# A change to a kernel

A Trainium2 kernel in Tile. Each change is traced through the code before it is run; then its result is given, and at the end why.

## The inputs

From the reference program:

~~~python
D_MODEL = 1024
BATCH = 1
SEQ = 512
DEPTH = 1
GRID_W = 64
HEAD_DIM = 64
NA_HEADS = 8
NA_KH_MAX = 8
NA_KW = 16
NA_QBLK = 16
NA_BAND = 2 * NA_KW
NA_W = NA_HEADS * HEAD_DIM
GQA_HEADS = 8
GQA_KV_HEADS = 2
GQA_QBLK = 128
ROPE_THETA = 10000.0
GQA_Q_W = GQA_HEADS * HEAD_DIM
GQA_KV_W = GQA_KV_HEADS * HEAD_DIM
MEM_TOKENS = 256
MEM_HEADS = 4
MEM_HEAD_DIM = 128
MEM_W = MEM_HEADS * MEM_HEAD_DIM
N_BRANCH = 3
BRANCH_WIDTH = 512
GATE_W = N_BRANCH * D_MODEL
IN_W = 3 * NA_W + GQA_Q_W + 2 * GQA_KV_W + MEM_W + GATE_W
N_EXPERTS = 16
EC_CAPACITY_FACTOR = 2
D_FF_EXPERT = 1024
LN_EPS = 1e-5
RMS_EPS = 1e-6
DN_ALPHA = (2 * DEPTH) ** 0.25
DN_BETA = (8 * DEPTH) ** -0.25
NEG_INF = -1e30
kernel_name = "hybrid_natten_gqa_mem_ec_moe_deepnorm"
_drawn_inputs = setup_inputs
def setup_inputs(seed: int = 0) -> dict:
    key = jax.random.key(seed)
    ks = jax.random.split(key, 20)
    def nrm(k, shape, scale):
        return jax.random.normal(k, shape, jnp.float32) * scale
    return {
        "x": nrm(ks[0], (BATCH, SEQ, D_MODEL), 1.0),
        "mem": nrm(ks[1], (BATCH, MEM_TOKENS, D_MODEL), 1.0),
        "w_in": nrm(ks[2], (DEPTH, D_MODEL, IN_W), D_MODEL ** -0.5),
        "b_gate": nrm(ks[3], (DEPTH, GATE_W), 0.1),
        "na_rpb": nrm(ks[4], (DEPTH, NA_HEADS, 2 * NA_KH_MAX - 1, 2 * NA_KW - 1), 0.05),
        "gqa_q_gain": 1.0 + nrm(ks[5], (DEPTH, HEAD_DIM), 0.1),
        "gqa_k_gain": 1.0 + nrm(ks[6], (DEPTH, HEAD_DIM), 0.1),
        "w_mem_kv": nrm(ks[7], (DEPTH, D_MODEL, 2 * MEM_W), D_MODEL ** -0.5),
        "w_branch": nrm(ks[8], (DEPTH, N_BRANCH, BRANCH_WIDTH, D_MODEL), BRANCH_WIDTH ** -0.5),
        "w_out": nrm(ks[9], (DEPTH, D_MODEL, D_MODEL), D_MODEL ** -0.5 * DN_BETA),
        "ln1_g": 1.0 + nrm(ks[10], (DEPTH, D_MODEL), 0.1),
        "ln1_b": nrm(ks[11], (DEPTH, D_MODEL), 0.02),
        "w_router": nrm(ks[12], (DEPTH, D_MODEL, N_EXPERTS), D_MODEL ** -0.5),
        "w_gate_up": nrm(ks[13], (DEPTH, N_EXPERTS, D_MODEL, 2 * D_FF_EXPERT), D_MODEL ** -0.5),
        "w_down": nrm(ks[14], (DEPTH, N_EXPERTS, D_FF_EXPERT, D_MODEL), D_FF_EXPERT ** -0.5 * DN_BETA),
        "ln2_g": 1.0 + nrm(ks[15], (DEPTH, D_MODEL), 0.1),
        "ln2_b": nrm(ks[16], (DEPTH, D_MODEL), 0.02),
    }
def setup_inputs(seed=0):
    import zlib
    import numpy as np
    out = dict(_drawn_inputs(seed))
    spreads = {}
    factors = {'b_gate': 8.0,
     'na_rpb': 26.693,
     'gqa_q_gain': 8.0,
     'gqa_k_gain': 8.0,
     'ln1_b': 2.799,
     'ln2_b': 2.869}
    for name, (base, spread) in spreads.items():
        noise = np.random.default_rng([zlib.crc32(name.encode()), seed]).standard_normal(out[name].shape)
        drawn = base * np.exp(spread * noise) if base else spread * noise
        out[name] = __import__('jax').numpy.asarray(drawn.astype(out[name].dtype))
    for name, factor in factors.items():
        out[name] = (out[name] * factor).astype(out[name].dtype)
    return out
~~~

## The kernel

This version passes the check below. Parts that the changes do not touch are left out, as marked.

~~~python
import math
from contextlib import ExitStack
import concourse.bass as bass
import concourse.tile as tile
from concourse import mybir
from concourse.masks import make_identity
from concourse._compat import with_exitstack
F32 = mybir.dt.float32
F32R = mybir.dt.float32r
F16 = mybir.dt.float16
I32 = mybir.dt.int32
AF = mybir.ActivationFunctionType
# ... lines 13 to 15 left out
P = 128
D = 1024
S = 512
KD = 8
# ... lines 20 to 28 left out
RING = (("Q2", 2), ("Q1", 2), ("Q5", 2), ("Q7", 2), ("Q4", 2), ("Q3", 2), ("Q6", 2), ("raw", 1), ("Q9", 2), ("VS", 1),
        ("G1", 2), ("M", 2))
# ... lines 31 to 37 left out
def _blocks():
    order = []
    for e in range(NEXP):
# ... lines 41 to 43 left out
        order += [("gu", e, k) for k in range(lead(e), KD)]
    order += [("dn", NEXP - 1, k) for k in range(4)]
    blocks, i, r = [], 0, 0
    while i < len(order):
# ... lines 48 to 56 left out
        if r == 0:
            blocks.insert([t for t, _, _ in blocks].index("raw") + 1, ("X", 0, order[i:i + 1]))
# ... lines 59 to 62 left out
def layer_kernel(ctx: ExitStack, tc: tile.TileContext, xt, xn, first0, wu, bgate, rpb, gains, wrt,
# ... lines 64 to 74 left out
    def R(tag, shape, name, dt=F32, bufs=None):
        return rp.tile(shape, dt, name=name, tag=tag, bufs=bufs)
# ... lines 77 to 81 left out
    def hi_lo(hi, lo, src, ref=None):
        nc.scalar.copy(hi, src)
        hi = hi if ref is None else ref
        nc.vector.tensor_tensor(lo, src, hi.bitcast(F32), op=ALU.subtract)
    def rsqrt(y, v, hv, a):
        nc.vector.tensor_scalar(y.bitcast(I32), v.bitcast(I32), -0.5, RSQRT_SEED, op0=ALU.mult, op1=ALU.add)
        nc.vector.tensor_scalar(hv, v, -0.5, None, op0=ALU.mult)
        for _ in range(3):
            nc.vector.tensor_tensor(a, y, y, op=ALU.mult)
            nc.vector.tensor_tensor(a, a, hv, op=ALU.mult)
            nc.vector.scalar_tensor_tensor(y, a, 1.5, y, op0=ALU.add, op1=ALU.mult)
    def rsqrt_col(var, scale):
        v, hv, y, a = (small([P, 1], n) for n in ("rq_v", "rq_h", "rq_y", "rq_a"))
        nc.gpsimd.tensor_scalar(v, var, scale, LN_EPS, op0=ALU.mult, op1=ALU.add)
        nc.gpsimd.tensor_scalar(hv, v, -0.5, None, op0=ALU.mult)
        nc.gpsimd.tensor_scalar(y.bitcast(I32), v.bitcast(I32), -0.5, RSQRT_SEED, op0=ALU.mult, op1=ALU.add)
        for _ in range(3):
            nc.gpsimd.tensor_scalar(a, y, hv, y, op0=ALU.mult, op1=ALU.mult)
            nc.gpsimd.tensor_scalar(y, a, 1.5, y, op0=ALU.add, op1=ALU.mult)
        return y
    twins = {}
    att = []
    def twin(tag):
        if tag not in twins:
            if tag == "raw":
                t = R("raw", [P, 2, 1024], "raw_twin")
            else:
                if not att:
                    att.append(R("Q7", [P, 4, 1024], "att_twin"))
                t = att[0][:, 0:2] if tag == "P" else att[0][:, 2:4]
            twins[tag] = [t, 0]
        t = twins[tag]
        t[1] += 1
        return t[0][:, (t[1] - 1) % 2]
    los = R("Q9", [P, 4, 1024], "los", F32R)
    NV = 30
    wide_v = []
    def home(i):
        if NV + 2 <= i < NV + 4:
            if not wide_v:
                wide_v.append(R("Q3", [P, 4, 1024], "whl_v", F32R))
            j = 2 * (i - NV - 2)
            return wide_v[0][:, j], wide_v[0][:, j + 1]
        i = (i - 2 * (i >= NV + 4) - NV) % 3
        return los[:, 3] if i == 2 else R("hi", [P, 1024], f"whi{i}", F32R, bufs=2), los[:, i]
    class Stream:
        AHEAD_DMA = 2
        def __init__(self):
            self.nd = 0
            self.ns = 0
            self.used = 0
            self.raw = {}
            self.hl = {}
        def _dma(self):
            i = self.nd
            if 2 <= i < 10:
                if i in (2, 6):
                    self.wide = R("Q4" if i == 2 else "Q5", [P, 4, 1024], f"raw{i}")
                t = self.wide[:, (i - 2) % 4]
            else:
                t = twin("raw")
            nc.sync.dma_start(t, wu[i])
            self.raw[i] = t
            self.nd += 1
            for f in after.pop(i, ()):
                f()
        def _split(self):
            i = self.ns
            if i >= self.nd:
                self._dma()
            raw = self.raw.pop(i)
            if i == N_UNITS - 1:
                both = R("VS", [P, 2, 1024], "wlast", F32R)
                hi, lo = both[:, 0], both[:, 1]
            else:
                hi, lo = home(i)
            hi_lo(hi, lo, raw)
            self.hl[i] = (hi, lo)
            self.ns += 1
        def prefetch(self, n=2):
            while self.ns < min(N_UNITS, self.used + n):
                self._split()
            while self.nd < min(N_UNITS, self.ns + self.AHEAD_DMA):
                self._dma()
        def take(self, n=1):
            while self.ns < self.used + n:
                self._split()
            r = [self.hl.pop(self.used + j) for j in range(n)]
            self.used += n
# ... lines 171 to 186 stand in the diff
    xl = R("G1", [P, KD, S], "xl", F32R)
# ... lines 188 to 211 stand in the diff
    nc.sync.dma_start(csn_t, csn)
    gain_t = consts[:, 256:384].rearrange("p (a d) -> p a d", a=2)
    nc.sync.dma_start(gain_t, bass.AP(tensor=gains.tensor, offset=gains.offset, ap=[[0, P], [64, 2], [1, 64]]))
    nc.gpsimd.tensor_scalar(gain_t[:, 0], gain_t[:, 0], 0.125, None, op0=ALU.mult)
    mask_t = consts[:, 384:480].rearrange("p (a d) -> p a d", a=3)
    nc.sync.dma_start(mask_t, nmask)
    bg_t = consts[:, 480:504]
    nc.sync.dma_start(bg_t, bgate)
    nc.gpsimd.tensor_scalar(bg_t, bg_t, 0.5, None, op0=ALU.mult)
    iota_t = cp.tile([P, CAP], F32, name="iota_t")
    nc.sync.dma_start(iota_t, iota)
    wr_t = cp.tile([P, KD, NEXP], F32, name="wr_t")
    nc.sync.dma_start(wr_t, wrt)
    lnT = cp.tile([P, 5, KD], F32, name="lnT")
    nc.sync.dma_start(lnT[:, :2], lnt)
    gb_s, gb_c, gb_t = (cp.tile([15, n], F32, name="gb_" + k)[:, :1] for k, n in (("s", 1), ("c", 1), ("t", 33)))
    pairs = cp.tile([P, 2, 64], F32, name="pairs")
    gsel = cp.tile([15, 4], F32R, name="gsel")
    nc.vector.tensor_reduce(gb_s, ident[:15, 9:15], axis=AX.X, op=ALU.add)
    nc.vector.tensor_scalar(gb_c, gb_s, -2.0, 1.0, op0=ALU.mult, op1=ALU.add)
    for i, (a, b) in enumerate(((7, 13), (8, 14), (0, 9))):
        nc.vector.tensor_tensor(gsel[:, i:i + 1], ident[:15, a:a + 1], ident[:15, b:b + 1], op=ALU.add)
    nc.vector.tensor_tensor(gb_t, ident[:15, 3:4], ident[:15, 11:12], op=ALU.add)
    nc.vector.tensor_tensor(gsel[:, 2:3], gsel[:, 2:3].bitcast(F32), gb_t, op=ALU.add)
    nc.vector.tensor_tensor(gb_t, ident[:15, 1:2], ident[:15, 10:11], op=ALU.add)
    for i in (4, 12):
        nc.vector.tensor_tensor(gsel[:, 3:4] if i == 12 else gb_t, gb_t, ident[:15, i:i + 1], op=ALU.add)
    gT = cp.tile([P, KD], F32, name="gT")
    nc.gpsimd.tensor_scalar(gT, lnT[:, 0], 1.0 / X_SCALE, None, op0=ALU.mult)
    def t_piece(acc, whi, wlo, rh, rl, nk):
        for k in range(nk):
            w_h, w_l = whi(k), wlo(k)
            nc.tensor.matmul(acc, w_h, rh[:, k], start=(k == 0), stop=False)
            nc.tensor.matmul(acc, w_h, rl[:, k], start=False, stop=False)
            nc.tensor.matmul(acc, w_l, rh[:, k], start=False, stop=(k == nk - 1))
    def t_unit(acc, u, rh, rl, low_last=False):
        h = u[0].rearrange("p (k c) -> p k c", k=KD)
        lo = u[1].rearrange("p (k c) -> p k c", k=KD)
        if low_last:
            for k in range(KD):
                nc.tensor.matmul(acc, h[:, k], rh[:, k], start=(k == 0), stop=False)
                nc.tensor.matmul(acc, h[:, k], rl[:, k], start=False, stop=False)
            for k in range(KD):
                nc.tensor.matmul(acc, lo[:, k], rh[:, k], start=False, stop=(k == KD - 1))
            return
        t_piece(acc, lambda k: h[:, k], lambda k: lo[:, k], rh, rl, KD)
    def n_chunk(acc, us, ah, al, m, hooks={}):
        c = slice(m * P, (m + 1) * P)
        for k in range(KD):
            hooks.get(k, lambda: None)()
            h = us[k // 4][0].rearrange("p (k c) -> p k c", k=4)[:, k % 4]
            lo = us[k // 4][1].rearrange("p (k c) -> p k c", k=4)[:, k % 4]
            nc.tensor.matmul(acc, ah[:, k, c], h, start=(k == 0), stop=False)
            nc.tensor.matmul(acc, ah[:, k, c], lo, start=False, stop=False)
            nc.tensor.matmul(acc, al[:, k, c], h, start=False, stop=(k == KD - 1))
    def wide_part(acc, u, kp, ah, al, m):
        c = slice(m * P, (m + 1) * P)
        h, lo = (x.rearrange("p (k c) -> p k c", k=2) for x in u)
        for k in range(2):
            kk = 2 * kp + k
# ... lines 272 to 290 stand in the diff
        ST["A5"] = zz[:, 0:2]
        ST["A6"] = zz[:, 2:4]
        mk = ST["A5"][:, 0].rearrange("p (h t) -> p h t", h=4)
        mv = ST["A6"][:, 0].rearrange("p (m f) -> p m f", m=2)
        qm = R("Q2", [P, 4, S], "qmT")
        ST.update(mkT=mk, mv=mv, qmT=qm)
        def k_item(h):
# ... lines 298 to 309 stand in the diff
            u, = ws.take()
            ws.prefetch()
            acc = PB("mm", f"qm{h}")
            t_unit(acc, u, xh, xl)
            yield
# ... lines 315 to 333 stand in the diff
    def rope_stages(q, zs, nh, which):
        n = NT * nh
        z = zs.rearrange("p m (h f) -> p (m h) f", f=64)
        sqf, t = ST["rope"]
        sq = sqf[:, :n * 64].rearrange("p (g f) -> p g f", f=64)
        t = t[:, :n * 64]
        zr = ST["zr"][:, q % 2, :n * 64]
        ss = small([P, n], f"ss{n}", bufs=1)
        rs = small([P, n], f"rs{n}", bufs=1)
        def s1():
            nc.scalar.activation(sq, z, AF.Square)
        def s2():
            nc.vector.tensor_reduce(ss, sq, axis=AX.X, op=ALU.add)
            nc.vector.tensor_scalar(ss, ss, 1.0 / 64.0, RMS_EPS, op0=ALU.mult, op1=ALU.add)
            rsqrt(rs, ss, small([P, n], f"sh{n}", bufs=1), small([P, n], f"sa{n}", bufs=1))
        def s3():
            nc.vector.tensor_tensor(z, z, rs[:, :, None].to_broadcast([P, n, 64]), op=ALU.mult)
            nc.vector.tensor_tensor(z, z, gain_t[:, which, None, :].to_broadcast([P, n, 64]), op=ALU.mult)
        def s4():
            z2 = zs.rearrange("p m (h i two) -> p m h i two", i=32, two=2)
            u2 = sqf[:, :n * 64].rearrange("p (m h i two) -> p m h i two", m=NT, i=32, two=2)
            t2 = t.rearrange("p (m h i two) -> p m h i two", m=NT, i=32, two=2)
            d2 = zr.rearrange("p (m h i two) -> p m h i two", m=NT, i=32, two=2)
            cb = csn_t[:, :, 0, None, :].to_broadcast([P, NT, nh, 32])
            sb = csn_t[:, :, 1, None, :].to_broadcast([P, NT, nh, 32])
            for i in range(2):
                nc.gpsimd.tensor_tensor(t2[:, :, :, :, i], z2[:, :, :, :, i], cb, op=ALU.mult)
                nc.gpsimd.tensor_tensor(u2[:, :, :, :, i], z2[:, :, :, :, 1 - i], sb, op=ALU.mult)
            for i, op in enumerate((ALU.subtract, ALU.add)):
                nc.gpsimd.tensor_tensor(d2[:, :, :, :, i], t2[:, :, :, :, i], u2[:, :, :, :, i], op=op)
        def heads_T(pair):
            tp = PB("mm", f"rT{q}{pair}", (P, NT, P))
            zc = zr.rearrange("p (m c) -> p m c", m=NT)
            for m in range(NT):
                nc.tensor.transpose(tp[:, m], zc[:, m, pair * P:(pair + 1) * P], ident)
            return tp.rearrange("p m c -> p (m c)")
        def sk():
            tp = heads_T(0)
            for g in range(2):
                src = tp[g * 64:g * 64 + 64]
                for o in (0, 64):
                    nc.scalar.copy(khh[o:o + 64, g], src)
                for o in (0, 64):
                    nc.vector.tensor_tensor(klo[o:o + 64, g], src, khh[o:o + 64, g].bitcast(F32), op=ALU.subtract)
        def sq_(pair):
            hp = 2 * (q - 1) + pair
            tp = heads_T(pair)
            for h in range(2):
                src = tp[h * 64:h * 64 + 64]
                d = ST["qs"][hp // 2][:, 2 * (hp % 2) + h]
                hb = 64 * (hp // 2)
                lb = 64 - hb
                nc.scalar.copy(d[hb:hb + 64], src)
                nc.vector.tensor_tensor(d[lb:lb + 64], src, d[hb:hb + 64].bitcast(F32), op=ALU.subtract)
        khh, klo = ST["khh"], ST["klo"]
        if which:
            return [s1, s2, s3, s4, sk]
        return [s1, s2, s3, s4, lambda: sq_(0), lambda: sq_(1)]
    def g_gqa():
        kk = R("Q6", [P, 4, S], "kk", F32R)
        qs = R("Q4", [P, 8, S], "qs", F32R)
        ST["b01"] = b01 = R("Q5", [P, 4, 1024], "ropevg")
        b1t = b01[:, 2:4]
        vg = b1t[:, 0, :512].rearrange("p (m f) -> p m f", m=NT)
        ST.update(khh=kk[:, 0:2], klo=kk[:, 2:4], vg=vg, qs=(qs[:, 0:4], qs[:, 4:8]),
                  rope=(vs_t[:, 0], b1t[:, 1]), zr=b01[:, 0:2])
        rope = []
        for q in range(3):
            us = ws.take(2)
            zs = ST["A5" if q % 2 else "A6"][:, 1, :512 if q == 0 else 1024].rearrange("p (m c) -> p m c", m=NT)
            for m in range(NT):
                acc = PB("mm", f"gq{q}{m}")
                n_chunk(acc[:, :256], us, xh, xl, m)
                ws.prefetch(2 if m == NT - 1 else 1)
                yield
                if q == 0:
                    nc.scalar.copy(zs[:, m], acc[:, :P])
                    nc.scalar.copy(vg[:, m], acc[:, P:256])
                else:
                    nc.scalar.copy(zs[:, m], acc[:, :256])
# ... lines 414 to 417 left out
    def g_na_v():
        v = ST["b01"][:, 0:2].rearrange("p a (b f) -> p (a b) f", f=S)
        ST["v_na"] = v
        us = ws.take(4)
        ws.prefetch(0)
        for m in range(NT):
            acc = PB("mm", f"nv{m}")
            for kp in range(4):
                wide_part(acc, us[kp], kp, xh, xl, m)
                if kp == 1 and m:
                    ws.prefetch((0, 1, 1, 2)[m])
                if kp % 2:
                    yield
# ... lines 431 to 435 left out
    def gate_piece(g, j, dst):
        u, = ws.take()
        ws.prefetch()
        acc = PB("mm", f"gate{g}{j}")
        t_unit(acc, u, xh, xl)
        return lambda: nc.scalar.activation(dst, acc, AF.Tanh, bias=bg_t[:, g * 8 + j:g * 8 + j + 1], scale=0.5)
    def proj_piece(u, jj, yh, yl, nm):
        acc = PB("mm", nm)
        h = u[0].rearrange("p (k c) -> p k c", k=4)[:, :, jj * P:(jj + 1) * P]
        lo = u[1].rearrange("p (k c) -> p k c", k=4)[:, :, jj * P:(jj + 1) * P]
        t_piece(acc, lambda k: h[:, k], lambda k: lo[:, k], yh, yl, 4)
        return acc
    def g_branch(g, first, pre=None):
        if first:
            ST["macc"] = R("M", [P, KD, S], "macc")
        macc = ST["macc"]
        for jp in range(4):
            th = []
            for jj in range(2):
# ... lines 455 to 457 left out
                yield
                ev()
            u, = ws.take()
            ws.prefetch()
            for jj in range(2):
                j = 2 * jp + jj
                acc = proj_piece(u, jj, *ST[f"y{g}"], f"pr{g}{j}")
                yield
                if first:
# ... lines 467 to 471 left out
            if pre:
                yield from pre(jp)
    def g_na_qk(hp):
# ... lines 475 to 478 left out
        for i in range(2):
            u, = ws.take()
            ws.prefetch()
            acc = PB("mm", f"nqk{hp}{i}")
            t_unit(acc, u, xh, xl)
            yield
# ... lines 485 to 499 left out
    def g_na_gates():
        sg = R("Q4", [P, KD, S], "sg")
        ST["sg"] = sg
        for j in range(8):
            ev = gate_piece(0, j, sg[:, j])
            yield
# ... lines 506 to 511 left out
    class MemUnit:
# ... lines 513 to 529 left out
        def T(self):
            self.t = PB("T", f"mt{self.hp}{self.m}", (P, 4, P))
            for i in range(4):
                nc.tensor.transpose(self.t[:, i], self.p[:, i // 2, (i % 2) * P:(i % 2 + 1) * P], ident)
# ... lines 534 to 543 left out
        def yev(self):
            yh, yl = ST["y2"]
            d = (slice(None), slice(2 * self.hp, 2 * self.hp + 2), slice(self.m * P, (self.m + 1) * P))
            hi_lo(yh[d], yl[d], self.y)
    class GqaUnit:
# ... lines 549 to 570 left out
        def T(self):
            self.t = []
            for h in range(2):
                t = PB("T", f"gt{self.hp}{self.m}{h}", (P, 4, P))
                for kc in range(4):
                    nc.tensor.transpose(t[:, kc], self.p[:, h, kc * P:(kc + 1) * P], ident)
# ... lines 577 to 588 left out
        def yev(self):
            yh, yl = ST["y1"]
            d = (slice(None), self.hp, slice(self.m * P, (self.m + 1) * P))
            hi_lo(yh[d], yl[d], self.y[:, :P])
# ... lines 593 to 612 left out
    class NaUnit:
# ... lines 614 to 617 left out
        def S(self):
            self.s = [PB("S", f"ns{self.id}{h}", (P, 2, 256)) for h in range(2)]
# ... lines 620 to 644 left out
        def T(self):
            self.t = [PB("T", f"nt{self.id}{h}", (P, 4, P)) for h in range(2)]
            for h in range(2):
                for i in range(2):
                    for kc in range(2):
                        nc.tensor.transpose(self.t[h][:, 2 * i + kc], self.p[:, h, i, kc * P:(kc + 1) * P], ident)
# ... lines 651 to 667 left out
        def yev(self):
            yh, yl = ST["y0"]
            d = (slice(None), self.hp, slice(2 * self.cp2 * P, 2 * (self.cp2 + 1) * P))
            hi_lo(yh[d].rearrange("p (i c) -> p i c", i=2), yl[d].rearrange("p (i c) -> p i c", i=2), self.y[:, :, :P])
    class Attn:
        def __init__(self):
            self.units = []
            self.pipe = [None, None]
        def add(self, us):
            self.units += us
        def step(self):
            u = self.units.pop(0) if self.units else None
            a, b = self.pipe
            if u is None and a is None and b is None:
# ... lines 682 to 702 left out
    def run(gen, every=0.0, delay=0):
        acc = -every * delay
        for _ in gen:
# ... lines 706 to 776 left out
    yg = R("Q2", [P, 8, S], "yg", F32R)
# ... lines 778 to 790 left out
    def between(jp):
        while at.units:
            at.step()
        if jp < 3:
            na_bias(jp + 1)
            yield from g_na_qk(jp + 1)
# ... lines 797 to 809 left out
    def router_scale():
        for i, w in ((1, wb_t), (0, wg_t)):
            nc.vector.tensor_tensor(w, wr_t, lnT[:, i, :, None].to_broadcast([P, KD, NEXP]), op=ALU.mult)
# ... lines 813 to 816 left out
    def router_centre():
        nc.vector.tensor_copy(rb, wps[0][:, NEXP:])
        nc.vector.scalar_tensor_tensor(wg_t, wps[0][:, None, :NEXP].to_broadcast([P, KD, NEXP]), -1.0 / D, wg_t,
# ... lines 820 to 836 left out
    mh = R("G0", [P, KD, S], "mh", F32R)
    ml = R("G1", [P, KD, S], "ml", F32R)
    macc = ST["macc"]
    def g_na_proj():
        late = []
        for jp in range(4):
            u, = ws.take()
            for jj in range(2):
                j = 2 * jp + jj
                acc = proj_piece(u, jj, *ST["y0"], f"pr0{j}")
                yield
# ... lines 848 to 850 left out
                if jj == 0:
                    if late:
                        lo_part(*late.pop(0))
                    ws.prefetch()
# ... lines 855 to 883 left out
    def r_transpose(m, k0, n=4):
# ... lines 885 to 887 left out
        for j in range(n):
            k = k0 + j
            nc.tensor.transpose(tp[:, j], x1(m)[:, k * P:(k + 1) * P], ident)
            XT[m, k] = t[:, j]
        nc.scalar.copy(t, tp)
    def r_logits(m, k0, n=4):
# ... lines 894 to 896 left out
        if k0 == 4:
            nc.tensor.matmul(lg, ident, lgA[:, m], start=True, stop=False)
# ... lines 899 to 932 left out
    def affinity(ms):
# ... lines 934 to 941 left out
        yield
# ... lines 943 to 945 left out
        yield
    def r_back(m):
        ap = PB("Y", f"ap{m}")
        nc.tensor.transpose(ap[:NEXP, :P], aff[:, m], ident)
# ... lines 950 to 966 left out
    def wo_part(acc, m, u, kp, c, n, last):
        h, lo = (x.rearrange("p (k c) -> p k c", k=2) for x in u)
        tok = slice(m * P, (m + 1) * P)
        for k in range(2):
            kk = 2 * kp + k
            nc.tensor.matmul(acc, mh[:, kk, tok], h[:, k, c:c + n], start=(kk == 0), stop=False)
            nc.tensor.matmul(acc, mh[:, kk, tok], lo[:, k, c:c + n], start=False, stop=False)
            nc.tensor.matmul(acc, ml[:, kk, tok], h[:, k, c:c + n], start=False, stop=(kk == KD - 1))
    accs = [PB(("mm", "mm", "mm", "Y")[m], f"wo{m}") for m in range(NT)]
    for kp in range(4):
        u, = ws.take()
        ws.prefetch(2)
        for m in range(NT):
            wo_part(accs[m], m, u, kp, 0, 512, kp == 3)
            if kp == 3:
                wo_evac(m, accs[m], 0, 512, 0)
# ... lines 983 to 986 left out
    us = ws.take(2)
    ws.prefetch(2)
    us += ws.take(2)
    ring.upto(9)
    def w_rest(m, c, n, q, hooks={}):
        acc = PB("S", f"woc{m}{c}")
        for kp in range(4):
            hooks.get(kp, lambda: None)()
            wo_part(acc[:, :n], m, us[kp], kp, c, n, kp == 3)
        wo_evac(m, acc, 512 + c, n, q)
    def rounds(src, lead, dst, back):
        for r in range(8):
# ... lines 999 to 1002 left out
            yield
            if r < 7:
                nc.vector.match_replace(out=win, in_to_replace=t, in_values=win, imm_value=-1.0)
                yield
# ... lines 1007 to 1009 left out
    def all_of(g):
        for _ in g:
# ... lines 1012 to 1014 left out
    def keep_warm(n):
        warm2 = PB("T", "warm2")
        for _ in range(n):
            nc.tensor.matmul(warm2[:, :P], ident, ident, start=True, stop=True)
# ... lines 1019 to 1027 left out
    def sort_first():
        for _ in range(8):
# ... lines 1030 to 1066 left out
    nc.tensor.matmul(thp[:, :NEXP], cut.to_broadcast([NEXP, P]), ident[:NEXP, :NEXP], start=True, stop=True)
# ... lines 1068 to 1075 left out
    for k in range(NT):
        for lo, hi, t in ((0, k, 1), (k + 1, NT, 0)):
            if lo < hi:
                nc.tensor.matmul(cnp[:, lo:hi], tri_t[t], msk[:, k:k + 1].to_broadcast([P, hi - lo, 2, NEXP]),
# ... lines 1080 to 1088 left out
    nc.scalar.copy(id16, ident)
# ... lines 1090 to 1105 left out
    def gather(qd, e0=0, n=4):
# ... lines 1107 to 1112 left out
        for f in range(KD):
# ... lines 1114 to 1124 left out
            yield
# ... lines 1126 to 1145 left out
    def gate_up(e, ks):
        qd, i = divmod(e, 4)
        if ks[0] == 0:
            GU[e] = (PB("S", f"g{e}"), PB("T", f"u{e}"))
        for k in ks:
            w = ring.get("gu", e, k)
            xs = XS[qd][k // 4][:, k % 4, i * CAP:(i + 1) * CAP]
            for b in range(2):
                for hf in range(2):
                    nc.tensor.matmul(GU[e][b][hf * 64:hf * 64 + 64], xs,
                                     w[b][hf] if isinstance(w[b], list) else w[b][:, hf * 512:hf * 512 + 512],
                                     start=(k == 0), stop=(k == KD - 1))
# ... lines 1158 to 1166 left out
    def h_transpose(e):
        h = HT[e]
        if e == NEXP - 1:
            t = HT[e] = homes[0]
            for i, copy in enumerate((nc.scalar.copy, nc.vector.tensor_copy)):
                tp = PB("mm", f"ht{e}{i}", (P, 2, P))
                for c in range(2):
                    nc.tensor.transpose(tp[:, c], h[:, (2 * i + c) * P:(2 * i + c + 1) * P], ident)
# ... lines 1175 to 1177 left out
        for c in range(4):
            nc.tensor.transpose(tp[:, c], h[:, c * P:(c + 1) * P], ident)
# ... lines 1180 to 1183 left out
    def down(e):
# ... lines 1185 to 1197 left out
        if e > 11:
# ... lines 1199 to 1201 left out
            for o in range(2):
                c = slice(o * 512, (o + 1) * 512)
                hi_lo(t[:64, c], t[64:, c], y[o * 64:o * 64 + 64], t[:64, c])
# ... lines 1205 to 1213 left out
        for o in range(2):
            c = slice(o * 512, (o + 1) * 512)
            hi_lo(yh[r, c], yl[r, c], y[o * 64:o * 64 + 64])
# ... lines 1217 to 1243 left out
    def norm_rows():
# ... lines 1245 to 1249 left out
        yield
# ... lines 1251 to 1256 left out
        yield
# ... lines 1258 to 1313 left out
    def own_tables():
        nc.gpsimd.tensor_tensor(pairs[:, 0], ident[:, :64], ident[:, 64:], op=ALU.add)
# ... lines 1316 to 1381 left out
    def own_norm(e, y, t):
# ... lines 1383 to 1389 left out
        yield
# ... lines 1391 to 1448 left out
    for e in range(NEXP):
        if e == 0:
            for ks in ((0, 1), (2, 3, 4), (5, 6, 7)):
                gate_up(0, ks)
                steps(g0, g0, g0)
            all_of(g0)
        elif e < NEXP - 1:
# ... lines 1456 to 1478 left out
            for k in range(lead(e), KD):
# ... lines 1480 to 1492 left out
                elif e == 13 and k == 4:
                    own_links()
                elif e == 13 and k in (5, 7):
                    combine_one(12, k - 5)
                    combine_one(12, k - 4)
                elif e == 14 and k in (3, 5):
                    combine_one(13, k - 3)
                    combine_one(13, k - 2)
                    all_stats(k - 3)
                    all_stats(k - 2)
        else:
            gate_up(e, (0,))
            own_rows(14, range(NT))
            h_transpose(e - 1)
            for m in range(NT):
                all_norm(m)
            gate_up(e, (1,))
            for m in range(NT - 1):
                all_affine(m)
            down(e - 1)
            n14 = own_norm(14, own14[0][:, 0], own14[0][:, 0])
            steps(n14)
            all_affine(3)
            for k in range(2, KD):
                gate_up(e, (k,))
                if k == 3:
                    all_of(n14)
                elif k > 3:
                    own_rows(15, (k - 4,))
        act_h(e)
        if e in (3, 7):
            all_of(gather(e // 4 + 1))
    h_transpose(NEXP - 1)
    down(NEXP - 1)
    all_of(own_norm(15, own[0], own14[0][:, 1]))
    own_out()
def _perm(a):
    return a.reshape(8, 8, 8, -1).swapaxes(0, 1).reshape(512, -1)
def _down_slots(w):
    import numpy as np
    a = w.reshape(NEXP, 4, 2, 128, 1024).swapaxes(2, 3).reshape(NEXP, 4, 128, 2048).copy()
    return a
def _expert_rows(wgu, wdn):
    import numpy as np
    dn = _down_slots(wdn)
    unit = {"gu": lambda e, k: wgu[e, k * P:(k + 1) * P], "dn": lambda e, k: dn[e, k]}
    return np.concatenate([np.stack([unit[t](e, k) for t, e, k in keys], 1).reshape(-1, 2048) for _, _, keys in _blocks()])
def _norm_rows(g1, b1, g2, b2):
    import numpy as np
    r = np.zeros((15, 1024), np.float32)
    for i in (0, 2, 9):
        r[i, 512:] = g2[512:]
    for i in (1, 10):
        r[i, 512:] = b2[512:]
    for i in (3, 5, 11):
        r[i, :512] = g2[:512]
    for i in (4, 6, 12):
        r[i, :512] = b2[:512]
    for i in (7, 13):
        r[i] = g1
    for i in (8, 14):
        r[i] = b1
    return r
def _prep(inp):
    import numpy as np
    f = np.float32
    x = np.asarray(inp["x"])[0]
    xp = _perm(x)
    w_in = np.asarray(inp["w_in"])[0]
    w_mem = np.asarray(inp["w_mem_kv"])[0]
    w_br = np.asarray(inp["w_branch"])[0]
    w_out = np.asarray(inp["w_out"])[0]
    def tu(w, c):
        return w[:, c:c + 128].reshape(8, 128, 128).swapaxes(0, 1).reshape(128, 1024)
    def nu(w, c, h):
        return w[h * 512:(h + 1) * 512, c:c + 256].reshape(4, 128, 256).swapaxes(0, 1).reshape(128, 1024)
    def wide(w, c, kp):
        return w[kp * 256:(kp + 1) * 256, c:c + 512].reshape(2, 128, 512).swapaxes(0, 1).reshape(128, 1024)
    def pu(g, jp):
        return w_br[g][:, jp * 256:(jp + 1) * 256].reshape(4, 128, 256).swapaxes(0, 1).reshape(128, 1024)
# ... lines 1573 to 1579 stand in the diff
    units += [wide(w_in, 1024, kp) for kp in range(4)]
    qk = lambda hp: [tu(w_in, hp * 128), tu(w_in, 512 + hp * 128)]
    units += qk(0)
    for jp in range(4):
        units += [gate(1, 2 * jp), gate(1, 2 * jp + 1), pu(1, jp)]
        if jp < 3:
            units += qk(jp + 1)
    units += [gate(0, j) for j in range(8)]
    units += [pu(0, jp) for jp in range(4)]
    units += [wide(w_out, o * 512, kp) for o in range(2) for kp in range(4)]
    assert len(units) == N_UNITS
    t = np.arange(512)
    b, r, c = t // 64, (t // 8) % 8, t % 8
    orig = r * 64 + b * 8 + c
    inv = (f(10000.0) ** (-np.arange(0, 32, 2, dtype=f) / f(32))).astype(f)
    ang = np.concatenate([r.astype(f)[:, None] * inv, (b * 8 + c).astype(f)[:, None] * inv], -1).astype(f)
    csn = np.stack([np.cos(ang), np.sin(ang)], 1).astype(f)
    csn = csn.reshape(4, 128, 2, 32).swapaxes(0, 1)
    p = np.arange(128)
    s = 8 * (p // 64) + p % 8
    nmask = np.zeros((128, 3, 32), f)
    for ty in range(3):
        v = -8 * ty + np.arange(32)[None, :]
        lo = s - 8
        lo = np.maximum(lo, 0) if ty == 0 else (np.minimum(lo, 0) if ty == 2 else lo)
        ok = (v >= lo[:, None]) & (v < lo[:, None] + 16)
        nmask[:, ty] = np.where(ok, 0.0, NEG)
    before = (orig[:, None] <= orig[None, :]).astype(np.float16)
    tri = np.stack([before[:128, 128:256], before[128:256, :128], before[:128, :128]])
    rpbp = np.zeros((8, 15, 63), f)
    rpbp[:, :, 16:47] = np.asarray(inp["na_rpb"])[0]
    rpbr = np.stack([rpbp[:, 7 - rr:15 - rr] for rr in range(8)])
    memt = np.asarray(inp["mem"])[0].T.reshape(8, 128, 256).swapaxes(0, 1)
# ... lines 1613 to 1619 stand in the diff
        "gains": np.stack([np.asarray(inp["gqa_q_gain"])[0], np.asarray(inp["gqa_k_gain"])[0]]),
        "wrt": np.asarray(inp["w_router"])[0].reshape(8, 128, 16).swapaxes(0, 1),
        "lnp": _norm_rows(*(np.asarray(inp[n])[0] for n in ("ln1_g", "ln1_b", "ln2_g", "ln2_b"))),
        "lnt": np.stack([np.asarray(inp[n])[0].reshape(8, 128).T for n in ("ln1_g", "ln1_b")], 1),
        "wx": _expert_rows(np.asarray(inp["w_gate_up"])[0], np.asarray(inp["w_down"])[0]),
        "csn": csn, "nmask": nmask, "tri": tri,
        "iota": np.broadcast_to(np.arange(1, 65, dtype=f), (128, 64)),
    }
_ORDER = ("xt", "xn", "first0", "wu", "bgate", "rpb", "gains", "wrt", "lnp", "lnt", "wx", "csn", "nmask", "tri", "iota")
def kernel(**inputs):
    import numpy as np
    import concourse.bacc as bacc
    from concourse.bass_utils import run_bass_kernel_spmd
    nc = bacc.Bacc("TRN2", target_bir_lowering=False, num_devices=1, dynamic_dma_scratch_size=1024)
    prep = _prep(inputs)
    arrays, args = {}, []
    for name in _ORDER:
        a = np.ascontiguousarray(prep[name])
        arrays[f"in_{name}"] = a
        args.append(nc.dram_tensor(f"in_{name}", a.shape, mybir.dt.from_np(a.dtype), kind="ExternalInput").ap())
    args.append(nc.dram_tensor("out_0", (128, 4, 1024), F32, kind="ExternalOutput").ap())
    with tile.TileContext(nc) as tc:
        layer_kernel(tc, *args)
    r = run_bass_kernel_spmd(nc, [arrays], core_ids=[0])
    o = r.results[0]["out_0"].swapaxes(0, 1).reshape(8, 8, 8, 1024).swapaxes(0, 1)
    return np.ascontiguousarray(o.reshape(1, 512, 1024))
~~~

## The check

Each version is built for the chip and then run in the instruction-level simulator with its race detector on. The run must end, and the outputs must be finite and agree with the reference within bounds. A version can fail by a data race, a semaphore race, a deadlock, NaN or inf, wrong values, a read of memory that it has not written, or a refusal by the build. The simulator fills memory that was never written with NaN and refuses most reads of bytes that still belong to an earlier tile. Tile gives a tile its slot at its first write; tiles of one tag take their slots in the order in which the code first writes them, while other ready work may be reordered; a deadlock over slots is found when the kernel is built.

## Change 1, to the kernel above

~~~diff
--- before.py
+++ after.py
@@ -171,16 +171,21 @@
             return r
     after = {}
     ws = Stream()
-    fr = R("Q2", [P, 4, 768], "first")
-    fh = R("M", [P, 4, 768], "firsth", F32R)
-    fl = R("Q6", [P, 4, 768], "firstl", F32R)
-    def first_part(t, k, o, n):
-        return t[:, k // 2, o + (k % 2) * n:o + (k % 2) * n + n]
+    fr = R("Q2", [P, 4096], "first")
+    fh = R("M", [P, 4096], "firsth", F32R)
+    fl = R("Q6", [P, 4096], "firstl", F32R)
+    def mem_at(t, k):
+        c = 768 * k if k < 4 else 2048 + 256 * k
+        return t[:, c:c + 256]
+    def first_w(t, k):
+        return t[:, 768 * k + 256:768 * k + 768]
+    def first_split(a, b):
+        hi_lo(fh[:, a:b], fl[:, a:b], fr[:, a:b])
     class Mem:
         def __init__(self, t):
             self.t = t
         def __getitem__(self, ix):
-            r = first_part(self.t, ix[1], 0, 256)
+            r = mem_at(self.t, ix[1])
             return r[:, ix[2]] if len(ix) > 2 else r
     memh, meml = Mem(fh), Mem(fl)
     xh = R("G0", [P, KD, S], "xh", F32R)
@@ -188,24 +193,22 @@
     xr = R("Q1", [P, KD, S], "xr")
     def load_x(c):
         nc.sync.dma_start(xr[:, 2 * c:2 * c + 2], xt[:, 2 * c:2 * c + 2])
-    for i in range(4):
-        nc.sync.dma_start(fr[:, i], first0[:, i])
-    ws.nd = 1
-    for _ in range(5):
+    for a, b in ((0, 768), (768, 1536), (1536, 2304), (2304, 3072), (3072, 4096)):
+        nc.sync.dma_start(fr[:, a:b], first0[:, a:b])
+    ws.nd = 2
+    for _ in range(4):
         ws._dma()
     for c in range(4):
         load_x(c)
         ws._dma()
-    for i in range(4):
-        hi_lo(fh[:, i], fl[:, i], fr[:, i])
-    ws.hl[0] = None
-    ws.ns = 1
+    ws.hl[0] = ws.hl[1] = None
+    ws.ns = 2
     def split_x(c):
         hi_lo(xh[:, 2 * c:2 * c + 2], xl[:, 2 * c:2 * c + 2], xr[:, 2 * c:2 * c + 2])
     ident = cp.tile([P, P], F32, name="ident")
     make_identity(nc, ident)
     warm = PB("Y", "warm")
-    for _ in range(9):
+    for _ in range(7):
         nc.tensor.matmul(warm[:, :P], ident, ident, start=True, stop=True)
     consts = R("oh", [P, 504], "consts")
     csn_t = consts[:, :256].rearrange("p (m a i) -> p m a i", m=NT, a=2)
@@ -272,19 +275,21 @@
             nc.tensor.matmul(acc, ah[:, kk, c], h[:, k], start=(kk == 0), stop=False)
             nc.tensor.matmul(acc, ah[:, kk, c], lo[:, k], start=False, stop=False)
             nc.tensor.matmul(acc, al[:, kk, c], h[:, k], start=False, stop=(kk == KD - 1))
-    def spin(n):
-        for _ in range(n):
-            nc.tensor.matmul(warm[:, :P], ident, ident, start=True, stop=True)
-    def first_unit(acc):
-        for i in range(4):
-            ks = (2 * i, 2 * i + 1)
-            spin(1)
-            for k in ks:
-                nc.tensor.matmul(acc, first_part(fh, k, 512, P), memh[:, k], start=(k == 0), stop=False)
-            spin(2)
-            for k in ks:
-                nc.tensor.matmul(acc, first_part(fh, k, 512, P), meml[:, k], start=False, stop=False)
-                nc.tensor.matmul(acc, first_part(fl, k, 512, P), memh[:, k], start=False, stop=(k == KD - 1))
+    def first_rows(accs):
+        for k in range(2):
+            for m in range(2):
+                nc.tensor.matmul(accs[m], mem_at(fr, k)[:, m * P:m * P + P], first_w(fr, k), start=(k == 0), stop=False)
+        for k in range(2, 4):
+            for a, b in ((fh, fh), (fl, fh), (fh, fl)):
+                for m in range(2):
+                    nc.tensor.matmul(accs[m], mem_at(a, k)[:, m * P:m * P + P], first_w(b, k), start=False, stop=False)
+    def late_rows(accs, u, kp):
+        h, lo = (x.rearrange("p (k c) -> p k c", k=2) for x in u)
+        for a, b in ((memh, h), (meml, h), (memh, lo)):
+            for k in range(2):
+                for m in range(2):
+                    nc.tensor.matmul(accs[m], a[:, 2 * kp + k, m * P:m * P + P], b[:, k], start=False,
+                                     stop=(kp == 3 and k == 1 and b is lo))
     ST = {}
     def g_mem():
         zz = R("Q3", [P, 4, 1024], "mkvzs")
@@ -298,12 +303,8 @@
             u, = ws.take()
             ws.prefetch()
             acc = PB("mm", f"mk{h}")
-            if h == 0:
-                first_unit(acc[:, :256])
-            else:
-                t_unit(acc[:, :256], u, memh, meml, h == 1)
-            if h >= 2:
-                split_x(h - 2)
+            t_unit(acc[:, :256], u, memh, meml)
+            split_x(h)
             yield
             nc.vector.tensor_copy(mk[:, h], acc[:, :256])
         def q_item(h):
@@ -315,19 +316,24 @@
             nc.scalar.activation(qm[:, h], acc, AF.Copy, scale=1.0 / math.sqrt(128.0))
         def v_items():
             accs = [PB("mm", f"mv{m}") for m in range(2)]
-            for kp in range(4):
+            ws.take(2)
+            for a, b in ((1536, 2304), (2304, 3072), (3072, 4096)):
+                first_split(a, b)
+            first_rows(accs)
+            yield
+            for kp in range(2, 4):
+                ws.prefetch(1)
+                if kp == 3:
+                    hi_lo(*(t[:, :1536].rearrange("p (k c) -> p k c", k=2)[:, :, :256] for t in (fh, fl, fr)))
+                    ws.prefetch(2)
                 u, = ws.take()
-                ws.prefetch()
-                for m in range(2):
-                    wide_part(accs[m], u, kp, memh, meml, m)
-                if kp < 2:
-                    split_x(2 + kp)
+                late_rows(accs, u, kp)
                 yield
             for m in range(2):
                 nc.scalar.copy(mv[:, m], accs[m])
+        yield from v_items()
         for h in range(4):
             yield from k_item(h)
-        yield from v_items()
         for h in range(4):
             yield from q_item(h)
     bg = []
@@ -1573,7 +1579,7 @@
     gate = lambda g, j: tu(w_in, 2816 + g * 1024 + j * 128)
     mk = lambda h: [tu(w_mem, h * 128)]
     qm = lambda h: [tu(w_in, 2304 + h * 128)]
-    units = mk(0) + mk(1) + mk(2) + mk(3) + [wide(w_mem, 512, kp) for kp in range(4)] + qm(0) + qm(1) + qm(2) + qm(3)
+    units = [wide(w_mem, 512, kp) for kp in range(4)] + mk(0) + mk(1) + mk(2) + mk(3) + qm(0) + qm(1) + qm(2) + qm(3)
     units += [nu(w_in, 1536 + q * 256, h) for q in (2, 0, 1) for h in range(2)]
     for jp in range(4):
         units += [gate(2, 2 * jp), gate(2, 2 * jp + 1), pu(2, jp)]
@@ -1613,7 +1619,8 @@
     return {
         "xt": xp.T.reshape(8, 128, 512).swapaxes(0, 1),
         "xn": xp.reshape(4, 128, 1024).swapaxes(0, 1),
-        "first0": np.concatenate([memt.reshape(128, 4, 512), units[0].reshape(128, 4, 256)], -1),
+        "first0": np.concatenate([np.concatenate([memt[:, :4], np.concatenate(units[:2], 1).reshape(128, 4, 512)], -1).reshape(128, 3072),
+                                  memt[:, 4:].reshape(128, 1024)], 1),
         "wu": np.stack(units),
         "bgate": np.asarray(inp["b_gate"])[0].reshape(24, 128).T,
         "rpb": rpbr,
~~~

### Trace

1. Hunks in diff order.
   - a) `fr`, `fh`, `fl` become [P, 4096] on tags Q2, M and Q6. `first_part` gives way to `mem_at`, `first_w` and `first_split`.
   - b) `first0` loads in five column pieces. `ws.nd` and `ws.ns` start at 2, `hl[0]` and `hl[1]` are None, the up-front split goes, and warm matmuls drop from 9 to 7.
   - c) `spin` and `first_unit` are replaced by `first_rows` and `late_rows`.
   - d) `k_item` is always a `t_unit`, with `split_x(h)` for every h.
   - e) `v_items` runs first: two "mm" accumulators, and splits moved inside it.
   - f) Host side: unit order is wide×4, mk×4, qm×4, and `first0` is a 2-D (128, 4096) array.

2. Layout. `memt[:, :4]` is (128,4,256). `units[:2]` joined on axis 1 is (128,2048), reshaped to (128,4,512). Unit 0 is (128, 2·512) for w rows 0–255 and unit 1 for rows 256–511, so block k holds weight chunk k. Joined on the last axis, each block is 768 wide: mem at 768k, weights at 768k+256. The tail is mem chunks 4–7 from column 3072. `mem_at` for k=4 gives 2048+1024=3072; k=7 gives 3840..4096. `first_w` for k=3 gives 2560..3072. All agree, and 3072+1024=4096 matches the tile.

3. Space. Each tile is 4096·4 = 16384 bytes. Tag Q2 also carries `yg` [P, 8, S], 16384 bytes, and M carries `macc`, 16384. For Q6 the printed `kk` is only 8192 bytes, but RING lists ("Q6", 2) beside ("Q2", 2) and ("M", 2), against 1 for "raw" and "VS", which hold [P, 2, 1024], 8192 bytes. A count of 2 is therefore 16384 bytes and the slot does not grow.

4. Q2 lifetime. `qm = R("Q2", [P, 4, S], "qmT")` is called at the start of `g_mem`, while `fr` is now still read inside `v_items`. Could the new tile take the slot early? A slot is taken at the first write, and `qmT` is first written by `nc.scalar.activation(qm[:, h], ...)` in `q_item`, after all of `v_items` in code order. The last reads of `fr` are the kp==3 `hi_lo`, earlier in the code, and they wait on no `qmT`. No cycle and no stale read.

5. Who writes `fh` and `fl`. `first_split` covers 1536–2304 (k=2), 2304–3072 (k=3) and 3072–4096 (mem 4–7) before `first_rows`. For k=0,1, `first_rows` reads only `fr`, loaded by the pieces (0,768) and (768,1536). For k=2,3 it reads `mem_at` and `first_w` of `fh`/`fl`, all written. `late_rows` kp=2 reads mem 4,5 and kp=3 reads mem 6,7, also written.
   - Mem chunks 0,1 of `fh`/`fl` are needed first by `t_unit` in `k_item(0)`. The kp==3 line views 1536 columns as (2,768) and takes `[:, :, :256]`, which is 0–256 and 768–1024, exactly `mem_at(·,0)` and `mem_at(·,1)`. The generator yields fh, fl, fr, in the order `hi_lo(hi, lo, src)`.
   - Columns 256–768 and 1024–1536 of `fh`/`fl` stay unwritten. Does anything read them? Only `first_w` on k=0,1 would, and it is called there with `fr` only. Closed.

6. Matmul operands. For k=0,1 both operands are F32 slices of `fr`: stationary [128,128], moving [128,512]. The Trainium skill's TensorE page gives a moving limit of 128×512 for every dtype. Output is 512 fp32, one bank. The later F32R matmuls add to the same fp32 bank; both operands of each are F32R, written through F32R tiles by ScalarE and VectorE. Legal.

7. Accumulation group. `start=(k == 0)` fires once for m=0 and once for m=1, on separate PB tiles, hence separate banks, so the skill's PSUM warning about two open groups sharing a bank × quadrant does not apply. Everything later has start False. `stop` needs kp==3, k==1 and `b is lo`; the third tuple holds the same `lo` object, so it is set once per m, on the last matmul to that accumulator.
   - Terms: k=0,1 full fp32; k=2..7 hi·hi, lo·hi and hi·lo. Each chunk appears once: 0–3 in `first_rows`, 4,5 at kp=2, 6,7 at kp=3. The sum is complete.

8. Stream indices. `nd=2`, four calls load 2–5 into the wide Q4 tile, and the x loop loads 6–9 into Q5; nd=10. The branch `2 <= i < 10` assigns `self.wide` at i=2, the first call, so it exists. Unit 1 no longer uses `twin("raw")`, so unit 10 now takes half 0 and unit 11 half 1. `nd < ns + AHEAD_DMA` loads i only after split i-2, so reuse of a half is ordered in code.

9. Trips through `take` and `prefetch`.
   - `take(2)`: ns=2, so no split; pops 0 and 1 (None, unused); used=2.
   - kp=2: `prefetch(1)` splits 2; take gives 2, used=3.
   - kp=3: `prefetch(1)` splits 3, `prefetch(2)` splits 4; take gives 3, used=4.
   - `k_item(0)`: take 4, used=5, splits 5 and 6. `k_item(2)`: take 6, used=7, splits 8, loads 10. `k_item(3)`: take 7, used=8, splits 9, loads 11.

   Units 4–7 are `mk(0..3)` in the new order and 8–11 are qm. At the start of `q_item(0)` used=8, ns=10, nd=12, the same as the earlier stream reached after its eight units, so later hooks keyed on unit numbers see the same state.

10. Home slots. `(i-30)%3` gives unit 2 → los[:,3]/los[:,2], 3 → hi/los[:,0], 4 → hi/los[:,1], 5 → the slot of 2, 6 → the slot of 3. Is split 5 or 6 coded before 2 or 3 is consumed? Both occur in `k_item(0)`, after `late_rows` for 2 and 3. Splitting 4 in kp=3 before `late_rows(…,3)` touches a third slot. "hi" with bufs=2 holds 3 and 4, then 6 replaces 3 after its last read. No cycle.

11. x and other moved writes. `split_x(h)` for h=0..3 writes all chunks of xh/xl before `q_item(0)` reads them; xr pieces 0–3 are loaded earlier. `mv` and `mk` are different parts of `zz`; changing which is written first does not change its slot. Both "mm" accumulators are copied out right after the loop, before the first `k_item` asks for another, so PSUM rotation proceeds.

12. Removed names. `first_part`, `spin` and `first_unit` have no remaining printed caller; hidden lines cannot be checked. `warm` is still written by seven matmuls on the written `ident`. `first0[:, a:b]` fits the new 2-D array. The background interleaving of `run` is left out; the yields of `v_items` drop from four to three, and no printed line counts them.

13. Weighing. No fault was found. The riskiest new access is the read of mem chunks 0,1 in `fh`/`fl` by `t_unit`, since they are split late; it is closed by `hi_lo(*(t[:, :1536]...[:, :, :256] for t in (fh, fl, fr)))`, coded before `k_item(0)`. Next is the late read of `fr` after the `qmT` tile() call, closed by the slot being taken at first write. The forecast is that the version passes.

Verdict before the run: it passes the check (chance of passing: 88 in 100).

### Result

The version passed the check.

## Why change 1 passed

A near version read memory that it had not written, or went out of bounds:

~~~text
RuntimeError: Attempt to read data for sbuf tensor firsth_71 (id: 8) accessed memory that's uninitialized
~~~

From that version to this one:

~~~diff
--- before.py
+++ after.py
@@ -318,7 +318,7 @@
             accs = [PB("mm", f"mv{m}") for m in range(2)]
             ws.take(2)
-            first_rows(accs)
             for a, b in ((1536, 2304), (2304, 3072), (3072, 4096)):
                 first_split(a, b)
+            first_rows(accs)
             yield
             for kp in range(2, 4):
~~~

The easiest place to break is the start of `v_items`. The up-front split `hi_lo(fh[:, i], fl[:, i], fr[:, i])` is gone, so `fh` and `fl` are unwritten when the generator starts. `first_rows` reads only `fr` for k=0,1, but for k=2,3 it reads `mem_at(a, k)` and `first_w(b, k)` of `fh` and `fl`. Those are columns 1536–2304 and 2304–3072.

The three `first_split(a, b)` calls write 1536 to 4096 and stand before `first_rows(accs)`, so every such read follows its write. Columns 3072–4096, the memory chunks 4 to 7, are then ready for `late_rows` as well.

The near version has the same lines with `first_rows(accs)` ahead of the loop. Its message names `firsth_71`, the tile of `fh`, as uninitialized. The likely first read is the k=2 matmul with `(fh, fh)`; the message does not name the instruction. The `fr` reads before it, in the four matmuls for k=0 and 1, have their loads.

The rule comes from the check: a version can fail by a read of memory that it has not written. Tile tracks dependencies from the accesses in code order, so a write coded after a read cannot feed it; moving the one line `first_rows(accs)` below the two-line loop is the whole difference.

On a chip. No chip run of this version is shown, and a pass in the simulator leaves that open.

The trace in hindsight. Step 5 decided it: "`first_split` covers 1536–2304 (k=2), 2304–3072 (k=3) and 3072–4096 (mem 4–7) before `first_rows`". That is the order the near version reverses. Step 13 ranked the later split of memory chunks 0 and 1 as the riskiest instead, but the deciding order had been closed in step 5.

Step 3 inferred the Q6 slot size from the RING counts, with other Q6 tiles unprinted; the pass settles that the build found space. Step 12 left hidden callers of removed names and the loop in `run` open; the pass settles both for this build and simulation.

To carry over. When an up-front split is moved into a consumer and narrowed to column ranges, list the columns each later matmul reads from the split tiles and check that the call writing them stands earlier in code order, while columns read straight from the raw tile need only its load.
